# Transformer block: differential and forgetting attention, gated merge, top-k expert rows

A Trainium2 kernel in raw Bass, and a series of changes to it. Each change is traced through the code, then its result is given.

The kernel processes 544 tokens as five tiles, projected in two groups (tile 0, then tiles 1 to 4), with the engines walking the same list `PLAN`, and the sync queue the list `WEIGHTS` drawn from it. The tensor engine does projections, attention scores, transposes and the expert sums in PSUM; the scalar engine takes exponentials and copies, and its queue carries the stores to and loads from the DRAM scratch `zT`; the vector engine does maxima, merges, norms, top-k and dot products. The sync queue streams weights through three buffers, and gpsimd gathers expert rows into a ring of seven slots. Queries are reloaded per tile into one buffer `qT`, and gates are loaded from `zT` just before the merge. Counting semaphores such as `scored`, `maxed`, `exped`, `merged_maps`, `turned` and `pv_done` order the engines, each wait value being computed from the tile and task number.

## The inputs

The reference program's inputs, by name, type and shape:

~~~text
x_prompt: float32 [1, 512, 1024]
x_sample: float32 [1, 32, 1024]
cache_a_k: float32 [1, 1, 512, 8, 2, 64]
cache_a_v: float32 [1, 1, 512, 8, 128]
cache_b_k: float32 [1, 1, 512, 8, 64]
cache_b_v: float32 [1, 1, 512, 8, 64]
cache_b_logf: float32 [1, 1, 512, 8]
rel_bias: float32 [32, 8]
w_in: float32 [1, 1024, 6664]
b_f: float32 [1, 8]
lam_q1: float32 [1, 64]
lam_k1: float32 [1, 64]
lam_q2: float32 [1, 64]
lam_k2: float32 [1, 64]
subln_g: float32 [1, 128]
w_pa: float32 [1, 1024, 1024]
w_pb: float32 [1, 512, 1024]
w_o: float32 [1, 1024, 1024]
norm1_g: float32 [1, 1024]
norm2_g: float32 [1, 1024]
peer_wq: float32 [1, 1024, 2048]
peer_subkeys: float32 [1, 8, 2, 128, 128]
peer_u: float32 [1, 16384, 1024]
peer_v: float32 [1, 16384, 1024]
final_g: float32 [1024]
~~~

## The kernel

This version passes the check below. Parts that the changes do not touch are left out, as marked.

~~~python
import math
from contextlib import ExitStack
import concourse.bass as bass
import numpy as np
from concourse import mybir
F32 = mybir.dt.float32
I32 = mybir.dt.int32
U32 = mybir.dt.uint32
ALU = mybir.AluOpType
ACT = mybir.ActivationFunctionType
AX = mybir.AxisListType
P = 128
D = 1024
KT = D // P
SEQ = 512
DEC = 32
PAST = 512
NTOK = SEQ + DEC
TILES = 5
HEADS = 8
DKA = 64
DVA = 128
DVB = 64
N_BUCKETS = 32
MAX_DIST = 128
CHUNK = 64
EPS = 1e-6
NEG = -1e30
LAMBDA_INIT = 0.8 - 0.6 * math.exp(-0.3 * 0)
TOPK = 16
SLOTS = HEADS * TOPK
N_KEYS = 128
PC = 16
CW = 256
WBUFS = 3
RING = 7
BLOCK = 4
HALF = BLOCK // 2
DIAGS = 9
STAGES = 3
QK_SCALE = DKA ** -0.5
REL = 384
QA, KA, VA, QB, KB, VB, FL, GL = 0, 1024, 2048, 3072, 3584, 4096, 4608, 4616
PROJ = [("f", FL, 0)]
PROJ += [("qa", QA + c, c // P) for c in range(0, 1024, CW)]
PROJ += [("qb", QB + c, c // P) for c in range(0, 512, CW)]
Q_CHUNKS = len(PROJ)
PROJ += [("g", GL + c, c // P) for c in range(0, 2048, CW)]
PROJ += [("ka", KA + c, c // P) for c in range(0, 1024, CW)]
PROJ += [("kb", KB + c, c // P) for c in range(0, 512, CW)]
PROJ += [("va", VA + c, c) for c in range(0, 1024, CW)]
PROJ += [("vb", VB + c, c) for c in range(0, 512, CW)]
CHUNKS = len(PROJ)
GROUPS = [(0,), (1, 2, 3, 4)]
LATER = 17
ZSTAGES = 4
FINISHED = 4
def rows_of(t):
    return P if t < TILES - 1 else DEC
def keys_of(t):
    return P * (t + 1) if t < TILES - 1 else NTOK
STEPS = [[v] for v in range(8)] + [[v, v + 1] for v in range(8, 16, 2)]
ATTEND, NORM_O, TURN_O = 1, 1 + len(STEPS) + 2, 2 + len(STEPS) + 2
YPROJ = TURN_O + 1
OPROJ = YPROJ + 4
NORM_X = OPROJ + 4
TURN_X = NORM_X + 1
QPROJ = TURN_X + 1
SCORE = QPROJ + 8
TOP = SCORE + 1
PIECES = TOP + 11
def score_tasks(v):
    return (2 * v, 2 * v + 1) if v < 8 else (v + 8,)
def weight_items(event):
# ... lines 75 to 99 left out
def wait_of(p):
    if ATTEND <= p < NORM_O or p >= TOP:
        return 5.0 if p < TOP else 4.0
    return 3.0 if p in (NORM_O, TURN_O, NORM_X, TURN_X) else 1.0
def spread(todo, cost, turns):
    total, done, n, out = sum(map(cost, todo)), 0.0, 0, []
    for b in range(turns):
# ... lines 107 to 145 left out
def cols_of_group(g):
    return sum(rows_of(t) for t in GROUPS[g])
# ... lines 148 to 154 left out
UNITS, SAVES = {}, {}
# ... lines 156 to 162 left out
PLAN = make_plan()
WEIGHTS = [item for event in PLAN for item in weight_items(event)]
# ... lines 165 to 170 left out
LANDED = landed_counts()
# ... lines 172 to 188 left out
ON_VECTOR = {"project": (0, 1, 2, 3, 4, 5, 6, 7), "attend": (1, 3, 6), "route": (), "turn": (), "nothing": (1, 4, 6)}
# ... lines 190 to 196 left out
ADDERS = adder_counts()
# ... lines 198 to 204 left out
MAKERS = maker_counts()
def v_adds(who, s):
    return max([count for name, count in ADDERS[:s] if name == who], default=0)
# ... lines 208 to 252 left out
def build(nc, d):
    with ExitStack() as ctx:
        def sb(name, shape, dt=F32):
            return ctx.enter_context(nc.sbuf_tensor(name, shape, dt))
        def sem(name):
            return ctx.enter_context(nc.semaphore(name))
        def psum(name, n):
            return ctx.enter_context(nc.psum_tensor(name, [P, n], F32))
# ... lines 261 to 303 left out
        F = sb("F", [P, 6272])
# ... lines 305 to 324 left out
        def fa(t):
            return front_t if t else front0
# ... lines 327 to 418 left out
        skew = nc.dram_tensor("skew", (HEADS, P * (REL + 1)), F32, kind="Internal").ap()
        zT = nc.dram_tensor("zT", (1536 + 2 * D, NTOK), F32, kind="Internal").ap()
        zT_t = zT.rearrange("(k p) n -> p k n", p=P)
        z_first = {"qa": 0, "qb": 8, "g": 12}
        block = ctx.enter_context(nc.Block())
        def group_of(t):
            return next(g for g, group in enumerate(GROUPS) if t in group)
        def group_cols(g):
            return slice(P * GROUPS[g][0], P * GROUPS[g][0] + cols_of_group(g))
        def h_cols(t):
            c0 = P * (t - GROUPS[group_of(t)][0])
            return slice(c0, c0 + rows_of(t))
        def tile_cols(t):
            return slice(P * t, P * t + rows_of(t))
        def x_rows(t):
            return d["x_prompt"][0, P * t:P * t + P, :] if t < 4 else d["x_sample"][0, :, :]
        def banks(t):
            return ps + ([acc[:, 0:512], acc[:, 512:1024]] if t == 0 else pz)
        def score_bank(t, n):
            if t == TILES - 1:
                return (ps_all, pz_all)[n % 2]
            return banks(t)[n % 4]
        def score_banks(t):
            return 4 if t < TILES - 1 else 2
        def wait_saved(engine, g, chunks=CHUNKS):
            for b in range(ZSTAGES):
                engine.wait_ge(z_saved[b], 16 * ((SAVES[g, chunks] + ZSTAGES - 1 - b) // ZSTAGES))
        def slots_of(t):
            return SLOTS if t < 4 else SLOTS // 4
        @block.sync
        def _(sp):
            sp.dma_start(hot, d["hot"]).then_inc(hot_landed, 16)
            sp.dma_start(rb, d["rel_bias"]).then_inc(hot_landed, 16)
            with nc.allow_non_contiguous_dma(reason="short rows"):
                for r in range(2):
                    sp.dma_start(bfcol[8 * r:8 * r + 8, :], d["b_f"].rearrange("o h -> h o")).then_inc(small_landed, 16)
                sp.dma_start(colg1[:, :], d["norm1_g"][0].rearrange("(k p) -> p k", p=P)).then_inc(small_landed, 16)
                sp.dma_start(colsub[:, :], d["subln_g"].rearrange("o p -> p o")).then_inc(small_landed, 16)
            sp.dma_start(decay[:, :], d["decay"]).then_inc(small_landed, 16)
            for n, name in enumerate(("lam_q1", "lam_k1", "lam_q2", "lam_k2")):
                sp.dma_start(lamw[:, n * DKA:(n + 1) * DKA], d[name].broadcast_to([P, DKA])).then_inc(small_landed, 16)
            def save_kv():
                sp.wait_ge(z_stored, UNITS[len(GROUPS) - 1, CHUNKS])
                sp.dma_start(d["o_kaT"].rearrange("(k p) n -> p k n", p=P), kaT[:, :, :]).then_inc(kv_saved, 16)
                sp.dma_start(d["o_kbT"].rearrange("(k p) n -> p k n", p=P), kbT[:, :, :]).then_inc(kv_saved, 16)
                sp.dma_start(d["o_va"][0:SEQ, :].rearrange("(k p) n -> p k n", p=P), va[:, 0:4, :]).then_inc(kv_saved, 16)
                sp.dma_start(d["o_va"][SEQ:NTOK, :], va[0:DEC, 4, :]).then_inc(kv_saved, 16)
                sp.dma_start(d["o_vb"][0:SEQ, :].rearrange("(k p) n -> p k n", p=P), vb[:, 0:4, :]).then_inc(kv_saved, 16)
                sp.dma_start(d["o_vb"][SEQ:NTOK, :], vb[0:DEC, 4, :]).then_inc(kv_saved, 16)
            last_z = max(n for n, (kind, piece) in enumerate(WEIGHTS) if kind == "z")
            for n, (kind, piece) in enumerate(WEIGHTS):
                if n == last_z + 1:
                    save_kv()
                if n == WBUFS:
                    sp.dma_start(va[64:96, TILES - 1, :], d["norm2_g"].broadcast_to([32, D])).then_inc(rows_landed, 16)
                    sp.dma_start(va[96:128, TILES - 1, :], d["final_g"].rearrange("(o n) -> o n", o=1).broadcast_to([32, D])
                                 ).then_inc(rows_landed, 16)
                if n >= WBUFS:
                    sp.wait_ge(w_used, n - WBUFS + 1)
                wb, landed = wbuf[:, n % WBUFS].rearrange("p k c -> p (k c)"), w_landed[n % WBUFS]
                src = d["w_" + kind][piece]
                sp.dma_start(wb[:, 0:src.shape[1]], src).then_inc(landed, 16)
        @block.gpsimd
        def _(pool):
            nc.gpsimd.memset(ident[:, :], 0.0).then_inc(zeroed, 1)
            nc.gpsimd.memset(causal[:, :], 0.0).then_inc(zeroed, 1)
            nc.gpsimd.memset(sel32[:, :], 0.0).then_inc(zeroed, 1)
            nc.gpsimd.memset(spread_g[:, :, :], 0.0).then_inc(zeroed, 1)
# ... lines 487 to 496 left out
            for b in range(4):
                nc.gpsimd.affine_select(out=sel32[:, :], in_=sel32[:, :], compare_op=ALU.not_equal, fill=1.0,
                                        base=-DEC * b, pattern=[[-1, DEC]], channel_multiplier=1).then_inc(consts, 1)
                if b < 3:
                    pool.wait_ge(consts, 6 + b)
            def gather(k, a, slot, waits):
                for who, value in waits:
                    pool.wait_ge(who, value)
                if waits:
                    pool.sem_inc(slot_free, 1)
                pool.indirect_dma_start(
                    out=ring[:, slot, :], out_offset=None, in_=d["uv"],
                    in_offset=bass.IndirectOffsetOnAxis(ap=stage[:, a, k:k + 1], axis=0),
                ).then_inc(row_landed[slot], 16)
            def experts(t, b, h):
                s0 = SLOTS * t + BLOCK * b
# ... lines 513 to 524 left out
                for k in range(HALF * h, HALF * h + HALF):
                    s = s0 + k
                    waits = []
                    if s >= RING:
                        who, count = ADDERS[s - RING]
                        waits = [(dotted, s - RING + 1), (adders[who], count)]
                    gather(k, a, s % RING, waits)
            for what, t, b in PLAN:
                if what == "experts":
                    experts(t, b // 2, b % 2)
        @block.scalar
        def _(act):
# ... lines 537 to 588 left out
            def project(g, i):
                n = cols_of_group(g)
                kind, col, f0 = PROJ[i]
                for m, unit in enumerate(units_of(g, i)):
# ... lines 593 to 608 left out
                    else:
# ... lines 610 to 614 left out
                        else:
                            b, turn = (SAVES[g, i] + m) % ZSTAGES, (SAVES[g, i] + m) // ZSTAGES
                            if turn:
                                act.wait_ge(z_saved[b], 16 * turn)
                            dst = zstage[:, b, 0:len(unit) * n].rearrange("p (j n) -> p j n", j=len(unit))
                            if kind == "g":
                                last = nc.scalar.activation(dst, pair, ACT.Sigmoid)
                            else:
                                last = nc.scalar.activation(dst, pair, ACT.Copy, scale=QK_SCALE)
                    last.then_inc(z_stored, 1)
                    if kind in z_first:
                        act.wait_ge(z_stored, z + 1)
                        k0 = z_first[kind] + f.start
                        act.dma_start(zT_t[:, k0:k0 + len(unit), group_cols(g)], dst).then_inc(z_saved[b], 16)
                if i == 3:
                    act.wait_ge(flog_ready, g + 1)
                    act.dma_start(d["o_lfT"][:, group_cols(g)], flog_g[0:8, 0:n]).then_inc(logf_saved, 16)
            def load_q(t):
                nq = rows_of(t)
                act.wait_ge(scored, 24 * t)
                wait_saved(act, group_of(t), Q_CHUNKS)
                act.dma_start(qT[:, :, 0:nq], zT_t[:, 0:12, tile_cols(t)]).then_inc(q_landed, 16)
            def load_past_logf():
                act.wait_ge(route_ready, TILES - 1)
                for r in range(2):
                    act.dma_start(flog[8 * r:8 * r + 8, 0:PAST], d["clfT"]).then_inc(clogf_landed, 16)
            def load_cache():
                act.wait_ge(pv_done, 16 * (TILES - 1))
                act.wait_ge(kv_saved, 16 * 6)
                act.dma_start(kaT[:, :, 0:PAST], d["ckaT"].rearrange("(k p) n -> p k n", p=P)).then_inc(cache_landed, 16)
                act.dma_start(kbT[:, :, 0:PAST], d["ckbT"].rearrange("(k p) n -> p k n", p=P)).then_inc(cache_landed, 16)
                act.dma_start(va[:, 0:4, :], d["cva"].rearrange("(k p) n -> p k n", p=P)).then_inc(cache_landed, 16)
                act.dma_start(vb[:, 0:4, :], d["cvb"].rearrange("(k p) n -> p k n", p=P)).then_inc(cache_landed, 16)
            def attend(t, s):
                nq, nk = rows_of(t), keys_of(t)
                for v in STEPS[s] if s < len(STEPS) else ():
                    for n in score_tasks(v):
                        act.wait_ge(maxed, 24 * t + n + 1)
                        if n >= 4:
                            m = n - 4
                            act.wait_ge(turned, 16 * t + (m // 2 if m < 16 else m - 8) + 1)
                        nc.scalar.activation(fa(t).prob[0:nq, n % 4, 0:nk], score_bank(t, n)[0:nq, 0:nk], ACT.Exp,
                                             bias=nmax[0:nq, n:n + 1], accum_out=rsum[0:nq, n:n + 1]
                                             ).then_inc(exped, 1)
                for u in STEPS[s - 1] if 1 <= s <= len(STEPS) else ():
                    act.wait_ge(turned, 16 * t + u + 1)
                    if u >= 2:
                        act.wait_ge(pv_done, 16 * t + u - 1)
                    full = nk // P
                    if nk % P:
                        nc.scalar.activation(fa(t).aT[0:nk % P, u % 2, full * nq:full * nq + nq],
                                             pt[0:nk % P, full * nq:full * nq + nq], ACT.Copy
                                             ).then_inc(tail_stored, 1)
                    nc.scalar.activation(fa(t).aT[:, u % 2, 0:full * nq], pt[:, 0:full * nq], ACT.Copy
                                         ).then_inc(turn_stored, 1)
            def turn_o(t, j):
                nq = rows_of(t)
                bank = po if j == 1 else pt
                act.wait_ge(o_turned, 3 * t + j + 1)
                src = bank[:, 0:4 * nq].rearrange("p (k q) -> p k q", k=4)
                if j == 0:
                    nc.scalar.activation(fa(t).obT[:, :, 0:nq], src, ACT.Copy).then_inc(oT_stored, 1)
                else:
                    nc.scalar.activation(fa(t).oaT[:, 4 * j - 4:4 * j, 0:nq], src, ACT.Copy,
                                         scale=colsub[:, 0:1]).then_inc(oT_stored, 1)
            def front(t, p):
                nq = rows_of(t)
                if p == 0:
                    if t == 0:
                        load_q(0)
                    if t == 1:
                        wait_saved(act, 1)
                        act.wait_ge(logf_saved, 16 * len(GROUPS))
                    if t == TILES - 1:
                        load_past_logf()
                elif ATTEND <= p < NORM_O:
                    attend(t, p - ATTEND)
                elif p == NORM_O:
                    rms_root_(nq, 0, 8)
                    turn_o(t, 0)
                elif p == TURN_O:
                    act.wait_ge(oa_normed, t + 1)
                    wait_saved(act, group_of(t))
                    act.dma_start(fa(t).gates[:, :, 0:nq], zT_t[:, 12:28, tile_cols(t)]).then_inc(gates_landed, 16)
                    act.dma_start(fa(t).xres[0:nq, :], x_rows(t)).then_inc(xres_landed, 16)
                    turn_o(t, 1)
                    turn_o(t, 2)
                    if 1 <= t < TILES - 1:
                        load_q(t + 1)
                    if t == TILES - 2:
                        load_cache()
                elif p == NORM_X:
                    act.wait_ge(x2_stored, 4 * t + 4)
                    if t >= 2:
                        act.wait_ge(y_saved, 16 * (t - 1))
                    rms_sum(xb[0:nq, t % 2, :], x2[0:nq, :], nq, 0)
                    rms_root_(nq, 0, 1)
                elif p == TURN_X:
                    for half, bank in enumerate((pt, po)):
                        act.wait_ge(xb_turned, 2 * t + half + 1)
                        nc.scalar.activation(fa(t).xbT[:, 4 * half:4 * half + 4, 0:nq],
                                             bank[:, 0:4 * nq].rearrange("p (k q) -> p k q", k=4), ACT.Copy
                                             ).then_inc(xbT_stored, 1)
                elif QPROJ <= p < SCORE:
                    for f in (2 * (p - QPROJ), 2 * (p - QPROJ) + 1):
                        act.wait_ge(pq_mm, PC * t + f + 1)
                        nc.scalar.activation(fa(t).pqT[:, f, 0:nq], banks(t)[f % 4][:, 0:nq], ACT.Copy).then_inc(pq_stored, 1)
                elif p == SCORE:
                    for q in range(4):
                        act.wait_ge(sc_mm, 4 * t + q + 1)
                        nc.scalar.activation(fa(t).sc[0:nq, 4 * q:4 * q + 4, :],
                                             banks(t)[q][0:nq, 0:512].rearrange("p (k q) -> p k q", k=4), ACT.Copy
                                             ).then_inc(sc_stored, 1)
                elif p == PIECES - 1:
                    act.wait_ge(g_shift, t + 1)
                    nc.scalar.activation(fa(t).cand[0:nq, :, 1, :], fa(t).cand[0:nq, :, 0, :], ACT.Exp).then_inc(g_exp, 1)
                    if t == 0:
                        load_q(1)
            def pack_sample():
                t = TILES - 1
                act.wait_ge(route_ready, t + 1)
                for q in range(1, 4):
                    pp = slice(DEC * q, DEC * q + DEC)
                    cols = slice(DEC * q, DEC * q + DEC)
                    act.dma_start(idx[pp, t % 2, 0:DEC], idx[0:DEC, t % 2, cols]).then_inc(packed, 16)
                    act.dma_start(gw[pp, t % 2, 0:DEC], gw[0:DEC, t % 2, cols]).then_inc(packed, 16)
                    act.dma_start(xb[pp, t % 2, :], xb[0:DEC, t % 2, :]).then_inc(packed, 16)
            def gelu(slot, count):
                act.wait_ge(dotted, count)
                nc.scalar.activation(gel[:, slot:slot + 1], dots[:, slot:slot + 1], ACT.Gelu).then_inc(gelued, 1)
            def make_diag(t, s):
                slot, j, n = s % RING, s % SLOTS, ADDERS[s][1]
# ... lines 747 to 750 left out
                if n > DIAGS:
                    act.wait_ge(v_added, n - DIAGS)
                act.wait_ge(gel_weighed, made)
                nc.scalar.activation(diag[:, (n - 1) % DIAGS, :], ident[:, :], ACT.Copy,
                                     scale=gelw[:, slot:slot + 1]).then_inc(diag_scaled, 1)
            def experts(t, b, h):
                s0 = SLOTS * t + BLOCK * b + HALF * h
# ... lines 758 to 762 left out
            def finish(t):
# ... lines 764 to 767 left out
                rms_root_(nq, 8, 9)
                act.wait_ge(y_ready, t + 1)
                out = d["o_y"][P * t:P * t + nq, :]
                act.dma_start(out, xb[0:nq, t % 2, :]).then_inc(y_saved, 16)
# ... lines 772 to 774 left out
            for what, t, p in PLAN:
# ... lines 776 to 781 left out
                elif what == "finish":
                    finish(t)
            act.wait_ge(kv_saved, 16 * 6)
            act.wait_ge(logf_saved, 16 * len(GROUPS))
            act.wait_ge(y_saved, 16 * TILES)
        @block.tensor
        def _(pe):
            item = [0]
            def next_w():
                n = item[0]
                pe.wait_ge(w_landed[n % WBUFS], LANDED[n])
                item[0] += 1
                return wbuf[:, n % WBUFS]
# ... lines 795 to 820 left out
            def project(g, i):
# ... lines 822 to 824 left out
                if i == 0:
                    pe.wait_ge(h_stored, 8 * (GROUPS[g][-1] + 1))
                for m, unit in enumerate(units_of(g, i)):
                    z = UNITS[g, i] + m
                    bank = pz[z % 2]
                    if z >= 2:
                        pe.wait_ge(z_stored, z - 1)
                    for j, x in enumerate(unit):
                        for k in range(KT):
# ... lines 834 to 841 left out
                    last.then_inc(z_mm, 1)
                pe.wait_ge(z_mm, UNITS[g, i + 1] if i + 1 < CHUNKS else UNITS[g, CHUNKS])
                pe.sem_inc(w_used, 1)
            def attend(t, step_):
# ... lines 846 to 848 left out
                if step_ == 0:
                    if t:
                        pe.wait_ge(sc_stored, 4 * t)
                    pe.wait_ge(z_stored, UNITS[group_of(t), CHUNKS])
                    pe.wait_ge(h_stored, 8 * TILES)
                    pe.wait_ge(bias_ready, 1)
                    pe.wait_ge(q_landed, 16 * (t + 1))
                    if t == TILES - 1:
                        pe.wait_ge(cache_landed, 64)
                    pe.wait_ge(foxq_ready, t + 1)
                    if t >= 2:
                        pe.wait_ge(y_ready, t - 1)
                def scores(n):
                    back = score_banks(t)
                    if n >= back:
                        pe.wait_ge(exped, 24 * t + n - back + 1)
                    s = score_bank(t, n)
                    if n < 16:
                        h, m = n // 2, n % 2
                        half = slice(64 * m, 64 * m + 64)
                        q, kk = qaT[half, h, cols], kaT[half, h, :]
                    else:
                        h = n - 16
                        half = slice(64 * (h % 2), 64 * (h % 2) + 64)
                        q, kk = qbT[half, h // 2, cols], kbT[half, h // 2, :]
                    nc.tensor.matmul(s[0:nq, 0:bank], q, kk[:, 0:bank], start=True, stop=False)
                    if nk > 512:
                        nc.tensor.matmul(s[0:nq, 512:nk], q, kk[:, 512:nk], start=True, stop=False)
                    if n < 16:
                        if t == 0:
                            last = nc.tensor.matmul(s[0:nq, 0:P], ident[0:nq, 0:nq], bias[0:nq, h, P:2 * P],
                                                    start=False, stop=True)
                        elif nk > 512:
                            nc.tensor.matmul(s[0:nq, 512 - P:512], ident[0:nq, 0:nq], bias[0:nq, h, 0:P],
                                             start=False, stop=True)
                            last = nc.tensor.matmul(s[0:nq, 512:nk], ident[0:nq, 0:nq], bias[0:nq, h, P:P + nk - 512],
                                                    start=False, stop=True)
                        else:
                            last = nc.tensor.matmul(s[0:nq, nk - 2 * P:nk], ident[0:nq, 0:nq], bias[0:nq, h, :],
                                                    start=False, stop=True)
                    else:
                        fq = foxq[:, h, 0:nq]
                        nc.tensor.matmul(s[0:nq, 0:bank], fq, ckey[:, 0:bank], start=False, stop=nk > 512)
                        if nk > 512:
                            nc.tensor.matmul(s[0:nq, 512:nk], fq, ckey[:, 512:nk], start=False, stop=False)
                        last = nc.tensor.matmul(s[0:nq, nk - nq:nk], ident[0:nq, 0:nq], causal[0:nq, 0:nq],
                                                start=False, stop=True)
                    last.then_inc(scored, 1)
                tiles = [(j, min(P, nk - P * j)) for j in range((nk + P - 1) // P)]
                def turn(u):
                    if u < 8:
                        pe.wait_ge(merged_maps, 8 * t + u + 1)
                        p = fa(t).prob[:, (2 * u) % 4, :]
                    else:
                        pe.wait_ge(exped, 24 * t + u + 8 + 1)
                        p = fa(t).prob[:, (u + 8) % 4, :]
                    if u >= 1:
                        pe.wait_ge(turn_stored, 16 * t + u)
                        if nk % P:
                            pe.wait_ge(tail_stored, u)
                    for j, w in tiles:
                        last = nc.tensor.transpose(pt[0:w, j * nq:(j + 1) * nq], p[0:nq, j * P:j * P + w],
                                                   ident[0:nq, 0:nq])
                    last.then_inc(turned, 1)
                def pv(u, second):
                    pe.wait_ge(turn_stored, 16 * t + u + 1)
                    if nk % P:
                        pe.wait_ge(tail_stored, u + 1)
                    if u >= 1 and not second:
                        pe.wait_ge(o_stored, 16 * t + u)
                    dv = DVA if u < 8 else DVB
                    o0 = DVB if second else 0
                    for j, w in tiles:
                        v_ = va[0:w, j, u * DVA:(u + 1) * DVA] if u < 8 else vb[0:w, j, (u - 8) * DVB:(u - 7) * DVB]
                        last = nc.tensor.matmul(po[0:nq, o0:o0 + dv], fa(t).aT[0:w, u % 2, j * nq:(j + 1) * nq], v_,
                                                start=(j == 0), stop=(j == len(tiles) - 1))
                    last.then_inc(pv_done, 1)
                ahead = score_banks(t) == 4
                if step_ == 0 and ahead:
                    for v in STEPS[0]:
                        for n in score_tasks(v):
                            scores(n)
                coming = step_ + ahead
                for v in STEPS[coming] if coming < len(STEPS) else []:
                    for n in score_tasks(v):
                        scores(n)
                before = STEPS[step_ - 1] if 1 <= step_ <= len(STEPS) else []
                for i in range(len(before)):
                    turn(before[i])
                    pv(before[i], i == 1)
            def turn_o(t, j):
                nq = rows_of(t)
                dst = po if j == 1 else pt
                for k in range(4):
                    src = fa(t).ob[0:nq, k * P:(k + 1) * P] if j == 0 else fa(t).oa[0:nq, (4 * j - 4 + k) * P:(4 * j - 3 + k) * P]
                    last = nc.tensor.transpose(dst[:, k * nq:(k + 1) * nq], src, ident[0:nq, 0:nq])
                last.then_inc(o_turned, 1)
            def front(t, p):
# ... lines 947 to 980 left out
                    pe.sem_inc(w_used, 1)
                elif OPROJ <= p < NORM_X:
                    if p == OPROJ:
                        pe.wait_ge(m_stored, 8 * t + 8)
                    c = p - OPROJ
                    w = next_w()
                    for k in range(8):
                        last = nc.tensor.matmul(banks(t)[c][0:nq, 0:CW], fa(t).mT[:, k, 0:nq], w[:, k, :],
                                                start=(k == 0), stop=(k == 7))
                    last.then_inc(o_mm, 1)
                    pe.wait_ge(o_mm, 4 * t + c + 1)
                    pe.sem_inc(w_used, 1)
                elif p == TURN_X:
                    pe.wait_ge(rows_landed, 32)
# ... lines 995 to 1002 left out
                elif QPROJ <= p < SCORE:
                    if p == QPROJ:
                        pe.wait_ge(xbT_stored, 2 * t + 2)
                    c = p - QPROJ
                    w = next_w()
                    for j in range(2):
                        f = 2 * c + j
                        if f >= 4:
                            pe.wait_ge(pq_stored, PC * t + f - 3)
                        for k in range(8):
                            last = nc.tensor.matmul(banks(t)[f % 4][:, 0:nq], w[:, k, j * P:(j + 1) * P],
                                                    fa(t).xbT[:, k, 0:nq], start=(k == 0), stop=(k == 7))
                        last.then_inc(pq_mm, 1)
                    pe.wait_ge(pq_mm, PC * t + 2 * c + 2)
                    pe.sem_inc(w_used, 1)
                elif p == SCORE:
                    subkT = next_w().rearrange("p a (b k) -> p (a b) k", b=2)
                    pe.wait_ge(pq_stored, PC * t + PC)
                    for q in range(4):
                        for k in range(4):
                            last = nc.tensor.matmul(banks(t)[q][0:nq, k * P:(k + 1) * P], fa(t).pqT[:, 4 * q + k, 0:nq],
                                                    subkT[:, 4 * q + k, :], start=True, stop=True)
                        last.then_inc(sc_mm, 1)
                    pe.wait_ge(sc_mm, 4 * t + 4)
                    pe.sem_inc(w_used, 1)
            def seed(t):
                nq = rows_of(t)
                if t:
                    pe.wait_ge(acc_read, t)
                else:
                    pe.wait_ge(sc_stored, 4)
                for c in range(2):
                    last = nc.tensor.matmul(acc[0:nq, c * 512:(c + 1) * 512], ident[0:nq, 0:nq],
                                            x2[0:nq, c * 512:(c + 1) * 512], start=True, stop=False,
                                            skip_group_check=True)
                last.then_inc(seeded, 1)
            def add_v(t, slot, parity, maker, count):
                nq = rows_of(t)
                pe.wait_ge(diag_scaled if maker == "scalar" else coef_set, count)
                for c in range(2):
                    last = nc.tensor.matmul(acc[0:nq, c * 512:(c + 1) * 512], diag[:, parity, 0:nq],
                                            ring[:, slot, D + c * 512:D + (c + 1) * 512],
                                            start=False, stop=False, skip_group_check=True)
                last.then_inc(v_added, 1)
            def close(t):
                nq = rows_of(t)
                pick = ident if t < TILES - 1 else sel32
                pe.wait_ge(v_added_dve, v_adds("vector", SLOTS * t + slots_of(t)))
                for c in range(2):
                    last = nc.tensor.matmul(acc[0:nq, c * 512:(c + 1) * 512], pick[:, 0:nq],
                                            vsum[:, c * 512:(c + 1) * 512], start=False, stop=True,
                                            skip_group_check=True)
                last.then_inc(summed, 1)
                coming = min(t + 1, TILES - 1)
                pe.wait_ge(xbT_stored, 2 * coming + 2)
                spread_row(nq, 1).then_inc(gf_spread, 1)
            def experts(t, b, h):
                for k in range(HALF * h, HALF * h + HALF):
                    s = SLOTS * t + BLOCK * b + k
                    who, n = ADDERS[s]
                    if who == "tensor":
                        add_v(t, s % RING, (n - 1) % DIAGS, *MAKERS[s])
                if b == slots_of(t) // BLOCK - 1 and h:
                    close(t)
            pe_stages = {"toeplitz": toeplitz, "turn_h": turn_h, "project": project, "front": front}
            held = None
            for what, t, p in PLAN:
                if what in ("experts", "finish") and held and not (what == "finish" and t < TILES - 1):
# ... lines 1071 to 1079 left out
        def _(dve):
# ... lines 1081 to 1125 left out
            def norm_h(t, _):
                rms_mean(rows_of(t), t, t + 1, D)
# ... lines 1128 to 1132 left out
            def project(g, i):
                if i == 1:
# ... lines 1135 to 1139 left out
                    step(nc.vector.memset(ones_g[:, 0:n], 1.0))
                    dve.wait_ge(z_stored, UNITS[g, 1])
                    step(nc.vector.tensor_scalar(fx[:, 0:n], fx[:, 0:n], 0.0, None, ALU.min))
                    nc.vector.tensor_tensor(flog_g[:, 0:n], fx[:, 0:n], fe[:, 0:n], ALU.subtract).then_inc(flog_ready, 1)
# ... lines 1144 to 1163 left out
            def attend(t, s):
                nq, nk = rows_of(t), keys_of(t)
                if s == 0:
                    open_attention(t)
                for v in STEPS[s] if s < len(STEPS) else ():
                    for n in score_tasks(v):
                        dve.wait_ge(scored, 24 * t + n + 1)
                        nc.vector.tensor_reduce(nmax[0:nq, n:n + 1], score_bank(t, n)[0:nq, 0:nk], AX.X, ALU.max,
                                                negate=True).then_inc(maxed, 1)
                for u in STEPS[s - 1] if 1 <= s <= len(STEPS) else ():
                    if u < 8:
                        dve.wait_ge(exped, 24 * t + 2 * u + 2)
                        step(nc.vector.reciprocal(rinv[0:nq, 2 * u:2 * u + 2], rsum[0:nq, 2 * u:2 * u + 2]))
                        step(nc.vector.tensor_scalar(coef[0:nq, u:u + 1], rinv[0:nq, 2 * u + 1:2 * u + 2],
                                                     rsum[0:nq, 2 * u:2 * u + 1], neglam[0:nq, :], ALU.mult, ALU.mult))
                        p0, p1 = fa(t).prob[0:nq, (2 * u) % 4, 0:nk], fa(t).prob[0:nq, (2 * u + 1) % 4, 0:nk]
                        nc.vector.scalar_tensor_tensor(p0, p1, coef[0:nq, u:u + 1], p0, ALU.mult, ALU.add
                                                       ).then_inc(merged_maps, 1)
                    else:
                        dve.wait_ge(exped, 24 * t + u + 9)
                        step(nc.vector.reciprocal(rinv[0:nq, u + 8:u + 9], rsum[0:nq, u + 8:u + 9]))
                for i, u in enumerate(STEPS[s - 2] if s >= 2 else ()):
                    dve.wait_ge(pv_done, 16 * t + STEPS[s - 2][-1] + 1)
                    dv = DVA if u < 8 else DVB
                    dst = fa(t).oa[0:nq, u * DVA:(u + 1) * DVA] if u < 8 else fa(t).ob[0:nq, (u - 8) * DVB:(u - 7) * DVB]
                    r = 2 * u if u < 8 else u + 8
                    nc.vector.tensor_scalar(dst, po[0:nq, DVB * i:DVB * i + dv], rinv[0:nq, r:r + 1],
                                            None, ALU.mult).then_inc(o_stored, 1)
# ... lines 1192 to 1203 left out
            def add_x(t, c):
# ... lines 1205 to 1207 left out
                nc.vector.tensor_tensor(x2[0:nq, cc], banks(t)[c][0:nq, 0:CW], fa(t).xres[0:nq, cc], ALU.add
                                        ).then_inc(x2_stored, 1)
            def max8(vals, src, count, half):
                for j in range(count):
                    last = nc.vector.max(vals(j)[:, 8 * half:8 * half + 8], src(j))
                step(last)
            def index8(vals, index, src, count, half):
                for j in range(count):
                    last = nc.vector.max_index(index(j)[:, 8 * half:8 * half + 8], vals(j)[:, 8 * half:8 * half + 8],
                                               src(j))
                step(last)
            def strike8(vals, src, count):
                for j in range(count):
                    last = nc.vector.match_replace(src(j), vals(j)[:, 0:8], src(j), -3.0e38)
                step(last)
            def top(t, i):
# ... lines 1224 to 1229 left out
                if i == 0:
                    dve.wait_ge(sc_stored, 4 * t + 4)
                    max8(v1, s1_, PC, 0)
                elif i == 1:
# ... lines 1234 to 1281 left out
            def front(t, p):
                nq = rows_of(t)
                if ATTEND <= p < NORM_O:
                    attend(t, p - ATTEND)
                elif p == NORM_O:
                    dve.wait_ge(o_stored, 16 * t + 16)
                    step(nc.vector.tensor_tensor(fa(t).sq[0:nq, :], fa(t).oa[0:nq, :], fa(t).oa[0:nq, :], ALU.mult))
                    step(nc.vector.tensor_reduce(sst[0:nq, 0:8], fa(t).sq[0:nq, :].rearrange("p (h e) -> p h e", h=HEADS),
                                                 AX.X, ALU.add))
                    rms_mean(nq, 0, 8, DVA, from_act=False)
                elif p == TURN_O:
                    rms_invert(nq, 0, 8)
                    oa_h = fa(t).oa[0:nq, :].rearrange("p (h e) -> p h e", h=HEADS)
                    nc.vector.tensor_tensor(oa_h, oa_h, sstat[0:nq, 0:8].rearrange("p (h o) -> p h o", o=1)
                                            .broadcast_to([nq, HEADS, DVA]), ALU.mult).then_inc(oa_normed, 1)
                elif YPROJ < p <= OPROJ:
                    merge(t, p - YPROJ - 1)
                elif OPROJ < p <= NORM_X:
                    if p == OPROJ + 1:
                        dve.wait_ge(xres_landed, 16 * (t + 1))
                    add_x(t, p - OPROJ - 1)
                    if p == NORM_X:
                        rms_mean(nq, 0, 1, D)
                elif p == TURN_X:
                    rms_invert(nq, 0, 1)
                    dve.wait_ge(x2_stored, 4 * t + 4)
                    dve.wait_ge(g2_spread, t + 1)
                    for c, bank in enumerate((pt, po)):
                        cc = slice(c * 512, (c + 1) * 512)
                        last = nc.vector.scalar_tensor_tensor(xb[0:nq, t % 2, cc], x2[0:nq, cc], sstat[0:nq, 0:1],
                                                              bank[0:nq, 0:512], ALU.mult, ALU.mult)
                    last.then_inc(xb_ready, 1)
                elif p >= TOP:
                    top(t, p - TOP)
            def dot(t, slot, landed):
                dve.wait_ge(row_landed[slot], landed)
                u = ring[:, slot, 0:D]
                nc.vector.tensor_tensor_reduce(out=u, in0=u, in1=xb[:, t % 2, :], scale=1.0, scalar=0.0,
                                               op0=ALU.mult, op1=ALU.add, accum_out=dots[:, slot:slot + 1]
                                               ).then_inc(dotted, 1)
            def weigh(t, slot, parity, g, gelus, adds):
                nq = rows_of(t)
                if adds is not None:
# ... lines 1325 to 1327 left out
                nc.vector.tensor_scalar(diag[:, parity, 0:nq], pick[:, 0:nq], gel[:, slot:slot + 1], g,
                                        ALU.mult, ALU.mult).then_inc(coef_set, 1)
            def add_v(slot, turn, g, gelus, coefs, adds):
                dve.wait_ge(gelued, gelus)
                c = coefd[:, turn:turn + 1]
                nc.vector.tensor_scalar(c, gel[:, slot:slot + 1], g, None, ALU.mult).then_inc(coefd_set, 1)
                dve.wait_ge(coefd_set, coefs)
                v = ring[:, slot, D:2 * D]
                if adds is None:
                    last = nc.vector.tensor_scalar(vsum[:, :], v, c, None, ALU.mult)
                else:
                    dve.wait_ge(v_added_dve, adds)
                    last = nc.vector.scalar_tensor_tensor(vsum[:, :], v, c, vsum[:, :], ALU.mult, ALU.add)
                last.then_inc(v_added_dve, 1)
            def half_block(t, q, h, j, more):
                def at(count, per_turn):
                    return count if more is None else more * per_turn + count
                def weight(k):
# ... lines 1346 to 1368 left out
            def finish(t):
# ... lines 1370 to 1377 left out
                for c, bank in enumerate((pt, po)):
                    cc = slice(c * 512, (c + 1) * 512)
                    last = nc.vector.tensor_tensor(xb[0:nq, t % 2, cc], xb[0:nq, t % 2, cc], bank[0:nq, 0:512], ALU.mult)
                last.then_inc(y_ready, 1)
            dve_stages = {"lambdas": lambdas, "bias": mask_bias, "norm_h": norm_h, "turn_h": turn_h, "project": project, "front": front}
            for what, t, p in PLAN:
# ... lines 1384 to 1389 left out
_OUTS = [("o_y", (NTOK, D)), ("o_kaT", (1024, NTOK)), ("o_kbT", (512, NTOK)), ("o_va", (NTOK, 1024)),
         ("o_vb", (NTOK, 512)), ("o_lfT", (HEADS, NTOK))]
def kernel(**inputs):
# ... lines 1393 to 1418 left out
    d = {n: nc.dram_tensor(f"in_{n}", v.shape, F32, kind="ExternalInput").ap() for n, v in a.items()}
    for name, shape in _OUTS:
        d[name] = nc.dram_tensor(name, shape, F32, kind="ExternalOutput").ap()
# ... lines 1422 to 1425 left out
    def pick(arr, w, shape):
        return np.ascontiguousarray(arr[w].reshape((1, 1) + (w.stop - w.start,) + shape))
# ... lines 1428 to 1433 left out
~~~

## The check

Each version is built for the chip and then run in the instruction-level simulator with its race detector on. The run must end, and the outputs must be finite and agree with the reference within bounds. A version can fail by a data race (a PSUM bank conflict among them), a semaphore race, a deadlock, NaN or inf, wrong values, a read of memory that it has not written, or a refusal by the build. The simulator fills memory that was never written with NaN and refuses most reads of bytes that still belong to an earlier tile.

## Change 1, to the kernel above

~~~diff
--- before.py
+++ after.py
@@ -680,13 +680,14 @@
             def front(t, p):
                 nq = rows_of(t)
                 if p == 0:
-                    if t == 0:
-                        load_q(0)
-                    if t == 1:
-                        wait_saved(act, 1)
+                    if t:
+                        act.wait_ge(scored, 24 * t)
+                    wait_saved(act, group_of(t))
+                    if t:
                         act.wait_ge(logf_saved, 16 * len(GROUPS))
+                    act.dma_start(qT[:, :, 0:nq], zT_t[:, 0:12, tile_cols(t)]).then_inc(q_landed, 16)
                     if t == TILES - 1:
-                        load_past_logf()
+                        load_cache()
                 elif ATTEND <= p < NORM_O:
                     attend(t, p - ATTEND)
                 elif p == NORM_O:
~~~

The change puts a `qT` load in every tile's `p == 0` piece and calls `load_cache` there for the last tile in place of `load_past_logf`, leaving the later calls as printed. Two things are to be checked: whether `q_landed` at `16 * (t + 1)` means that tile `t`'s `qT` has landed, and whether `clogf_landed` reaches the count that the readers of `flog` need.

`pe.wait_ge(q_landed, 16 * (t + 1))` allows for one load of 16 per tile, and every load writes the one buffer `qT[:, :, 0:nq]`. Tile 0 is loaded once, at `p == 0`. Tile 1 is loaded twice: by `load_q(1)` at `PIECES - 1` of tile 0, which the diff leaves, and by the new `act.dma_start(qT[:, :, 0:nq], ...)` in its own `p == 0`.

The count therefore runs 16, 32, 48, while `attend(1, 0)` on the tensor engine waits for 32. Tile 0's load and one copy of tile 1 open that wait, and the other copy may still be writing `qT` as `scores` reads it: a data race. It is no formality, since tile 2's wait for 48 is met before tile 2's own load has landed.

For `flog`, `load_past_logf()` made the two DMAs that raise `clogf_landed` to 32, and its call is replaced. `load_cache()` now has two calls, giving 128 against `pe.wait_ge(cache_landed, 64)`. Both faults belong to the last tile, so the race on `qT` at tile 1 is met first.

Verdict: it fails with a data race.

Result: the version failed with a data race.

~~~text
RaceCondition: Single-core race (core 0)
READ(qT) without proper synchronization with prior op WRITE(qT) that updates q_landed to 48, but this READ only waited on q_landed >= 32. The prior op is SDMA packets on HWDGE queue of Activation (qActDynamicHW) engines 0,1,2,3,4,5,6,7,8,9,10,11,12,13,14,15 (#69 on engine 0).
Prior Instruction I-4842 : ACT DMACopy wait:S[logf_saved]>=32 out=[dt.float32@qT_set:[[1536, 128], [128, 12], [1, 128]]] in=[dt.float32@zT_set+128:[[544, 128], [69632, 12], [1, 128]]] queue=qActDynamicHW mode=Copy oob_is_err=True cce_op=AluOpType.bypass single_packet=False ant_dge_precooked=True  update:S[q_landed]+=16
[cut]
~~~

## Change 2, to the kernel above

This one passes the check and is taken as given; a later change starts from it.

~~~diff
--- before.py
+++ after.py
@@ -44,7 +44,6 @@
 PROJ = [("f", FL, 0)]
 PROJ += [("qa", QA + c, c // P) for c in range(0, 1024, CW)]
 PROJ += [("qb", QB + c, c // P) for c in range(0, 512, CW)]
-Q_CHUNKS = len(PROJ)
 PROJ += [("g", GL + c, c // P) for c in range(0, 2048, CW)]
 PROJ += [("ka", KA + c, c // P) for c in range(0, 1024, CW)]
 PROJ += [("kb", KB + c, c // P) for c in range(0, 512, CW)]
@@ -52,7 +51,7 @@
 PROJ += [("vb", VB + c, c) for c in range(0, 512, CW)]
 CHUNKS = len(PROJ)
 GROUPS = [(0,), (1, 2, 3, 4)]
-LATER = 17
+LATER = 10
 ZSTAGES = 4
 FINISHED = 4
 def rows_of(t):
@@ -457,18 +456,7 @@
             sp.dma_start(decay[:, :], d["decay"]).then_inc(small_landed, 16)
             for n, name in enumerate(("lam_q1", "lam_k1", "lam_q2", "lam_k2")):
                 sp.dma_start(lamw[:, n * DKA:(n + 1) * DKA], d[name].broadcast_to([P, DKA])).then_inc(small_landed, 16)
-            def save_kv():
-                sp.wait_ge(z_stored, UNITS[len(GROUPS) - 1, CHUNKS])
-                sp.dma_start(d["o_kaT"].rearrange("(k p) n -> p k n", p=P), kaT[:, :, :]).then_inc(kv_saved, 16)
-                sp.dma_start(d["o_kbT"].rearrange("(k p) n -> p k n", p=P), kbT[:, :, :]).then_inc(kv_saved, 16)
-                sp.dma_start(d["o_va"][0:SEQ, :].rearrange("(k p) n -> p k n", p=P), va[:, 0:4, :]).then_inc(kv_saved, 16)
-                sp.dma_start(d["o_va"][SEQ:NTOK, :], va[0:DEC, 4, :]).then_inc(kv_saved, 16)
-                sp.dma_start(d["o_vb"][0:SEQ, :].rearrange("(k p) n -> p k n", p=P), vb[:, 0:4, :]).then_inc(kv_saved, 16)
-                sp.dma_start(d["o_vb"][SEQ:NTOK, :], vb[0:DEC, 4, :]).then_inc(kv_saved, 16)
-            last_z = max(n for n, (kind, piece) in enumerate(WEIGHTS) if kind == "z")
             for n, (kind, piece) in enumerate(WEIGHTS):
-                if n == last_z + 1:
-                    save_kv()
                 if n == WBUFS:
                     sp.dma_start(va[64:96, TILES - 1, :], d["norm2_g"].broadcast_to([32, D])).then_inc(rows_landed, 16)
                     sp.dma_start(va[96:128, TILES - 1, :], d["final_g"].rearrange("(o n) -> o n", o=1).broadcast_to([32, D])
@@ -629,18 +617,22 @@
                 if i == 3:
                     act.wait_ge(flog_ready, g + 1)
                     act.dma_start(d["o_lfT"][:, group_cols(g)], flog_g[0:8, 0:n]).then_inc(logf_saved, 16)
-            def load_q(t):
-                nq = rows_of(t)
-                act.wait_ge(scored, 24 * t)
-                wait_saved(act, group_of(t), Q_CHUNKS)
-                act.dma_start(qT[:, :, 0:nq], zT_t[:, 0:12, tile_cols(t)]).then_inc(q_landed, 16)
-            def load_past_logf():
+                if i == CHUNKS - 1 and g == len(GROUPS) - 1:
+                    act.wait_ge(z_stored, UNITS[g, CHUNKS])
+                    save_kv()
+            def save_kv():
+                act.dma_start(d["o_kaT"].rearrange("(k p) n -> p k n", p=P), kaT[:, :, :]).then_inc(kv_saved, 16)
+                act.dma_start(d["o_kbT"].rearrange("(k p) n -> p k n", p=P), kbT[:, :, :]).then_inc(kv_saved, 16)
+                act.dma_start(d["o_va"][0:SEQ, :].rearrange("(k p) n -> p k n", p=P), va[:, 0:4, :]).then_inc(kv_saved, 16)
+                act.dma_start(d["o_va"][SEQ:NTOK, :], va[0:DEC, 4, :]).then_inc(kv_saved, 16)
+                act.dma_start(d["o_vb"][0:SEQ, :].rearrange("(k p) n -> p k n", p=P), vb[:, 0:4, :]).then_inc(kv_saved, 16)
+                act.dma_start(d["o_vb"][SEQ:NTOK, :], vb[0:DEC, 4, :]).then_inc(kv_saved, 16)
+            def load_cache():
+                act.wait_ge(pv_done, 16 * (TILES - 1))
                 act.wait_ge(route_ready, TILES - 1)
+                act.wait_ge(kv_saved, 16 * 6)
                 for r in range(2):
                     act.dma_start(flog[8 * r:8 * r + 8, 0:PAST], d["clfT"]).then_inc(clogf_landed, 16)
-            def load_cache():
-                act.wait_ge(pv_done, 16 * (TILES - 1))
-                act.wait_ge(kv_saved, 16 * 6)
                 act.dma_start(kaT[:, :, 0:PAST], d["ckaT"].rearrange("(k p) n -> p k n", p=P)).then_inc(cache_landed, 16)
                 act.dma_start(kbT[:, :, 0:PAST], d["ckbT"].rearrange("(k p) n -> p k n", p=P)).then_inc(cache_landed, 16)
                 act.dma_start(va[:, 0:4, :], d["cva"].rearrange("(k p) n -> p k n", p=P)).then_inc(cache_landed, 16)
@@ -680,13 +672,14 @@
             def front(t, p):
                 nq = rows_of(t)
                 if p == 0:
-                    if t == 0:
-                        load_q(0)
-                    if t == 1:
-                        wait_saved(act, 1)
+                    if t:
+                        act.wait_ge(scored, 24 * t)
+                    wait_saved(act, group_of(t))
+                    if t:
                         act.wait_ge(logf_saved, 16 * len(GROUPS))
+                    act.dma_start(qT[:, :, 0:nq], zT_t[:, 0:12, tile_cols(t)]).then_inc(q_landed, 16)
                     if t == TILES - 1:
-                        load_past_logf()
+                        load_cache()
                 elif ATTEND <= p < NORM_O:
                     attend(t, p - ATTEND)
                 elif p == NORM_O:
@@ -694,15 +687,10 @@
                     turn_o(t, 0)
                 elif p == TURN_O:
                     act.wait_ge(oa_normed, t + 1)
-                    wait_saved(act, group_of(t))
                     act.dma_start(fa(t).gates[:, :, 0:nq], zT_t[:, 12:28, tile_cols(t)]).then_inc(gates_landed, 16)
                     act.dma_start(fa(t).xres[0:nq, :], x_rows(t)).then_inc(xres_landed, 16)
                     turn_o(t, 1)
                     turn_o(t, 2)
-                    if 1 <= t < TILES - 1:
-                        load_q(t + 1)
-                    if t == TILES - 2:
-                        load_cache()
                 elif p == NORM_X:
                     act.wait_ge(x2_stored, 4 * t + 4)
                     if t >= 2:
@@ -728,8 +716,6 @@
                 elif p == PIECES - 1:
                     act.wait_ge(g_shift, t + 1)
                     nc.scalar.activation(fa(t).cand[0:nq, :, 1, :], fa(t).cand[0:nq, :, 0, :], ACT.Exp).then_inc(g_exp, 1)
-                    if t == 0:
-                        load_q(1)
             def pack_sample():
                 t = TILES - 1
                 act.wait_ge(route_ready, t + 1)
~~~

## Change 3, on top of change 2

This one passes the check and is taken as given; later changes start from it.

~~~diff
--- before.py
+++ after.py
@@ -439,9 +439,9 @@
             return banks(t)[n % 4]
         def score_banks(t):
             return 4 if t < TILES - 1 else 2
-        def wait_saved(engine, g, chunks=CHUNKS):
+        def wait_saved(engine, g):
             for b in range(ZSTAGES):
-                engine.wait_ge(z_saved[b], 16 * ((SAVES[g, chunks] + ZSTAGES - 1 - b) // ZSTAGES))
+                engine.wait_ge(z_saved[b], 16 * ((SAVES[g, CHUNKS] + ZSTAGES - 1 - b) // ZSTAGES))
         def slots_of(t):
             return SLOTS if t < 4 else SLOTS // 4
         @block.sync
~~~

## Change 4, on top of change 3

~~~diff
--- before.py
+++ after.py
@@ -842,8 +842,6 @@
                     if t == TILES - 1:
                         pe.wait_ge(cache_landed, 64)
                     pe.wait_ge(foxq_ready, t + 1)
-                    if t >= 2:
-                        pe.wait_ge(y_ready, t - 1)
                 def scores(n):
                     back = score_banks(t)
                     if n >= back:
@@ -877,7 +875,7 @@
                         nc.tensor.matmul(s[0:nq, 0:bank], fq, ckey[:, 0:bank], start=False, stop=nk > 512)
                         if nk > 512:
                             nc.tensor.matmul(s[0:nq, 512:nk], fq, ckey[:, 512:nk], start=False, stop=False)
-                        last = nc.tensor.matmul(s[0:nq, nk - nq:nk], ident[0:nq, 0:nq], causal[0:nq, 0:nq],
+                        last = nc.tensor.matmul(s[0:nq, nk - nq:nk], ident[:, 0:nq], causal[:, 0:nq],
                                                 start=False, stop=True)
                     last.then_inc(scored, 1)
                 tiles = [(j, min(P, nk - P * j)) for j in range((nk + P - 1) // P)]
@@ -909,19 +907,25 @@
                         last = nc.tensor.matmul(po[0:nq, o0:o0 + dv], fa(t).aT[0:w, u % 2, j * nq:(j + 1) * nq], v_,
                                                 start=(j == 0), stop=(j == len(tiles) - 1))
                     last.then_inc(pv_done, 1)
+                if step_ == 1 and t >= 2:
+                    pe.wait_ge(y_ready, t - 1)
                 ahead = score_banks(t) == 4
                 if step_ == 0 and ahead:
                     for v in STEPS[0]:
                         for n in score_tasks(v):
                             scores(n)
                 coming = step_ + ahead
-                for v in STEPS[coming] if coming < len(STEPS) else []:
-                    for n in score_tasks(v):
-                        scores(n)
+                todo = [n for v in (STEPS[coming] if coming < len(STEPS) else []) for n in score_tasks(v)]
                 before = STEPS[step_ - 1] if 1 <= step_ <= len(STEPS) else []
+                for i in range(max(len(todo), len(before))):
+                    if i < len(todo):
+                        scores(todo[i])
+                    if i < len(before):
+                        turn(before[i])
                 for i in range(len(before)):
-                    turn(before[i])
                     pv(before[i], i == 1)
+            def streamed(t):
+                return P
             def turn_o(t, j):
                 nq = rows_of(t)
                 dst = po if j == 1 else pt
~~~

The change interleaves `scores` with `turn` ahead of `pv`, moves the `y_ready` wait to `step_ == 1`, widens the `causal` matmul to all partitions, and adds `streamed`. Two things are to be checked: whether in tile `TILES - 1` each `turn` can get its `merged_maps` count while `scores(todo[1])` is unissued, and whether the `y_ready` wait precedes every write to `pt` or `po` that `finish` requires.

For tile `TILES - 1`, t = 4, `score_banks(t)` is 2, so `ahead` is False and `coming` equals `step_`. At `step_` 1, `todo` is [2, 3] and `before` is [0]; the new loop issues `scores(2)`, `turn(0)`, `scores(3)`. `turn(0)` waits for `merged_maps` at 8 * 4 + 0 + 1 = 33.

The vector engine raises that count in its own `attend(4, 1)`, but only after the loop over `STEPS[1]`, which waits for `scored` at 99 and then at 100. `scores(2)` supplies 99. The count 100 comes from `scores(3)`, which stands behind `turn(0)` on the tensor queue. The tensor engine waits for the merge, the merge stands behind the wait for `scored` at 100, and that score stands behind the tensor engine's wait. The circle is closed. Tiles 0 to 3 escape it, because `ahead` had tasks 2 and 3 scored at `step_` 0.

The `y_ready` wait does hold: `before` is empty at `step_` 0, so `turn` and `pv` first write `pt` and `po` at `step_` 1, after the wait. The run still cannot end.

Verdict: it deadlocks.

Result: the version deadlocked.

~~~text
DeadlockException: Deadlock detected!
simulate(): machine quiescent with 46 timeline(s) still parked — deadlock:
  core 0 I-11671: parked on DeviceAcquire { device: Engine { engine: PE, component: WAIT_STAGE }, role: OTHER, parts: DeviceParts { mask: 65535, mode: 0 } }
  core 0 I-11671: parked on SemWait { wait: SyncWait { sync_type: semaphore, id: 149, ant_name: Some("merged_maps"), wait_mode: sem_ge_imm, wait_value: Some(33), wait_reg: None }, receive_overhead_ns: 29 }
  core 0 I-11672: parked on DeviceAcquire { device: Engine { engine: PE, component: WAIT_STAGE }, role: OTHER, parts: DeviceParts { mask: 65535, mode: 0 } }
  core 0 I-11673: parked on DeviceAcquire { device: Engine { engine: PE, component: WAIT_STAGE }, role: OTHER, parts: DeviceParts { mask: 65535, mode: 0 } }
[cut]
~~~

## Change 5, on top of change 3

~~~diff
--- before.py
+++ after.py
@@ -970,8 +970,10 @@
                         pe.wait_ge(m_stored, 8 * t + 8)
                     c = p - OPROJ
                     w = next_w()
+                    if c >= 2:
+                        pe.wait_ge(x2_stored, 4 * t + c - 1)
                     for k in range(8):
-                        last = nc.tensor.matmul(banks(t)[c][0:nq, 0:CW], fa(t).mT[:, k, 0:nq], w[:, k, :],
+                        last = nc.tensor.matmul(ps[c % 2][0:nq, 0:CW], fa(t).mT[:, k, 0:nq], w[:, k, :],
                                                 start=(k == 0), stop=(k == 7))
                     last.then_inc(o_mm, 1)
                     pe.wait_ge(o_mm, 4 * t + c + 1)
@@ -993,10 +995,10 @@
                     w = next_w()
                     for j in range(2):
                         f = 2 * c + j
-                        if f >= 4:
-                            pe.wait_ge(pq_stored, PC * t + f - 3)
+                        if f >= 2:
+                            pe.wait_ge(pq_stored, PC * t + f - 1)
                         for k in range(8):
-                            last = nc.tensor.matmul(banks(t)[f % 4][:, 0:nq], w[:, k, j * P:(j + 1) * P],
+                            last = nc.tensor.matmul(ps[f % 2][:, 0:nq], w[:, k, j * P:(j + 1) * P],
                                                     fa(t).xbT[:, k, 0:nq], start=(k == 0), stop=(k == 7))
                         last.then_inc(pq_mm, 1)
                     pe.wait_ge(pq_mm, PC * t + 2 * c + 2)
@@ -1005,8 +1007,10 @@
                     subkT = next_w().rearrange("p a (b k) -> p (a b) k", b=2)
                     pe.wait_ge(pq_stored, PC * t + PC)
                     for q in range(4):
+                        if q >= 2:
+                            pe.wait_ge(sc_stored, 4 * t + q - 1)
                         for k in range(4):
-                            last = nc.tensor.matmul(banks(t)[q][0:nq, k * P:(k + 1) * P], fa(t).pqT[:, 4 * q + k, 0:nq],
+                            last = nc.tensor.matmul(ps[q % 2][0:nq, k * P:(k + 1) * P], fa(t).pqT[:, 4 * q + k, 0:nq],
                                                     subkT[:, 4 * q + k, :], start=True, stop=True)
                         last.then_inc(sc_mm, 1)
                     pe.wait_ge(sc_mm, 4 * t + 4)
@@ -1015,16 +1019,14 @@
                 nq = rows_of(t)
                 if t:
                     pe.wait_ge(acc_read, t)
-                else:
-                    pe.wait_ge(sc_stored, 4)
                 for c in range(2):
                     last = nc.tensor.matmul(acc[0:nq, c * 512:(c + 1) * 512], ident[0:nq, 0:nq],
                                             x2[0:nq, c * 512:(c + 1) * 512], start=True, stop=False,
                                             skip_group_check=True)
                 last.then_inc(seeded, 1)
-            def add_v(t, slot, parity, maker, count):
+            def add_v(t, slot, parity, count):
                 nq = rows_of(t)
-                pe.wait_ge(diag_scaled if maker == "scalar" else coef_set, count)
+                pe.wait_ge(coef_set, count)
                 for c in range(2):
                     last = nc.tensor.matmul(acc[0:nq, c * 512:(c + 1) * 512], diag[:, parity, 0:nq],
                                             ring[:, slot, D + c * 512:D + (c + 1) * 512],
@@ -1047,7 +1049,7 @@
                     s = SLOTS * t + BLOCK * b + k
                     who, n = ADDERS[s]
                     if who == "tensor":
-                        add_v(t, s % RING, (n - 1) % DIAGS, *MAKERS[s])
+                        add_v(t, s % RING, (n - 1) % DIAGS, n)
                 if b == slots_of(t) // BLOCK - 1 and h:
                     close(t)
             pe_stages = {"toeplitz": toeplitz, "turn_h": turn_h, "project": project, "front": front}
~~~

The change makes the tensor engine alternate `ps[0]` and `ps[1]` in `OPROJ`, `QPROJ` and `SCORE`, drops a wait in `seed`, and has `add_v` wait on `coef_set` alone. Two things are to be checked: whether the scalar and vector engines read each result from the bank it was written to, and whether `coef_set` reaching `n` means the `diag` slot is ready, whichever engine made it.

For tile 0, `banks(t)` is `ps + [acc[:, 0:512], acc[:, 512:1024]]`, so `banks(0)[2]` is `acc[:, 0:512]`. The diff sends the `OPROJ` product for c = 2 to `ps[0]`. The vector engine's `add_x` is unchanged: it adds `banks(t)[c][0:nq, 0:CW]`, and `CW` is 256.

So `add_x(0, 2)` reads columns 0 to 255 of `acc`. Tile 0's attention uses that bank for `keys_of(0)` = 128 columns, and `seed` fills `acc` only from `x2`, which `add_x` is still building. Tile 0's `YPROJ` pieces wrote columns 0 to 255 of that bank before, so this read takes a stale result in place of the `OPROJ` product. On the scalar engine, `banks(t)[f % 4]` and `banks(t)[q]` mismatch in the same way, and in `SCORE` the copy for q = 2 reads `banks(0)[2][0:nq, 0:512]`, of which columns 256 to 511 are read without having been written.

As for `coef_set`, `weigh` on the vector engine raises it, while `make_diag` on the scalar engine raises `diag_scaled`. After a scalar-made `diag`, `coef_set` lags behind `n`, and `add_v` waits for a count that does not match its slot. That is a second fault, but experts run after routing, so the read of `acc` is met first.

Verdict: it reads memory that it has not written, or goes out of bounds.

Result: the version read memory that it had not written, or went out of bounds.

~~~text
RuntimeError: Attempt to read data for psum tensor acc (id: 5) accessed memory that's partially uninitialized
~~~
